# A change to a kernel

A Trainium2 kernel in Tile. Each change is traced through the code before it is run; then its result is given, and at the end why.

## The inputs

From the reference program:

~~~python
D_MODEL = 1024
BATCH = 1
SEQ = 1024
DEPTH = 2
N_META = 16
N_A_LAYERS = DEPTH // 2
N_B_LAYERS = DEPTH - N_A_LAYERS
POOL_WINDOWS = (2, 4, 8, 16)
N_POOL_GROUPS = len(POOL_WINDOWS)
POOL_GROUP_DIM = D_MODEL // N_POOL_GROUPS
HEAD_DIM = 64
N_Q_HEADS = D_MODEL // HEAD_DIM
N_KV_HEADS = max(1, N_Q_HEADS // 8)
GROUP = N_Q_HEADS // N_KV_HEADS
ATTN_DIM = N_Q_HEADS * HEAD_DIM
KV_DIM = N_KV_HEADS * HEAD_DIM
WINDOW = 128
BLOCK = 128
N_BUCKETS = 32
MAX_DISTANCE = 128
D_FF = (((8 * D_MODEL + 2) // 3 + 255) // 256) * 256
EPS = 1e-6
PAD_FRONT = (-N_META) % BLOCK
kernel_name = "yoco_pool_swa_sink_hybrid"
_drawn_inputs = setup_inputs
def setup_inputs(seed: int = 0) -> dict:
    key = jax.random.key(seed)
    ks = jax.random.split(key, 24)
    f32 = jnp.float32
    def nrm(k, shape, scale):
        return jax.random.normal(k, shape, f32) * scale
    def gain(k, shape):
        return jnp.ones(shape, f32) + 0.05 * jax.random.normal(k, shape, f32)
    return {
        "x": nrm(ks[0], (BATCH, SEQ, D_MODEL), 1.0),
        "meta_tokens": nrm(ks[1], (N_META, D_MODEL), 1.0),
        "norm_mix_pre": gain(ks[2], (DEPTH, D_MODEL)),
        "norm_mix_post": gain(ks[3], (DEPTH, D_MODEL)),
        "norm_ffn_pre": gain(ks[4], (DEPTH, D_MODEL)),
        "norm_ffn_post": gain(ks[5], (DEPTH, D_MODEL)),
        "pool_w": nrm(ks[6], (N_A_LAYERS, N_POOL_GROUPS, POOL_GROUP_DIM, POOL_GROUP_DIM), POOL_GROUP_DIM ** -0.5),
        "pool_scale": gain(ks[7], (N_A_LAYERS, D_MODEL)) + 0.05 * jax.random.normal(ks[8], (N_A_LAYERS, D_MODEL), f32),
        "kv_norm": gain(ks[9], (D_MODEL,)),
        "w_k": nrm(ks[10], (D_MODEL, KV_DIM), D_MODEL ** -0.5),
        "b_k": nrm(ks[11], (KV_DIM,), 0.02),
        "w_v": nrm(ks[12], (D_MODEL, KV_DIM), D_MODEL ** -0.5),
        "b_v": nrm(ks[13], (KV_DIM,), 0.02),
        "w_q": nrm(ks[14], (N_B_LAYERS, D_MODEL, ATTN_DIM), D_MODEL ** -0.5),
        "b_q": nrm(ks[15], (N_B_LAYERS, ATTN_DIM), 0.02),
        "w_o": nrm(ks[16], (N_B_LAYERS, ATTN_DIM, D_MODEL), ATTN_DIM ** -0.5),
        "b_o": nrm(ks[17], (N_B_LAYERS, D_MODEL), 0.02),
        "sinks": nrm(ks[18], (N_B_LAYERS, N_Q_HEADS), 0.5),
        "rel_bias": nrm(ks[19], (N_BUCKETS, N_Q_HEADS), 0.3),
        "w_gate_up": nrm(ks[20], (DEPTH, D_MODEL, 2 * D_FF), D_MODEL ** -0.5),
        "w_down": nrm(ks[21], (DEPTH, D_FF, D_MODEL), D_FF ** -0.5),
    }
def setup_inputs(seed=0):
    import zlib
    import numpy as np
    out = dict(_drawn_inputs(seed))
    spreads = {}
    factors = {'b_k': 44.238, 'b_q': 5.253, 'sinks': 8.0}
    for name, (base, spread) in spreads.items():
        noise = np.random.default_rng([zlib.crc32(name.encode()), seed]).standard_normal(out[name].shape)
        drawn = base * np.exp(spread * noise) if base else spread * noise
        out[name] = __import__('jax').numpy.asarray(drawn.astype(out[name].dtype))
    for name, factor in factors.items():
        out[name] = (out[name] * factor).astype(out[name].dtype)
    return out
~~~

## The kernel

This version passes the check below. Parts that the changes do not touch are left out, as marked.

~~~python
import math
from contextlib import ExitStack
import concourse.bass as bass
import concourse.tile as tile
from concourse import mybir
from concourse.masks import make_identity
from concourse._compat import with_exitstack
F32 = mybir.dt.float32
F32R = mybir.dt.float32r
AF = mybir.ActivationFunctionType
ALU = mybir.AluOpType
P = 128
D = 1024
NK = D // P
L = 1040
NMETA = 16
DFF = 2816
NF = DFF // P
NH = 16
EPS = 1e-6
NEG = -1.0e30
WINDOWS = (2, 4, 8, 16)
CA = ((0, 528, 264), (528, 512, 512))
CB = ((16, 512, 512), (528, 512, 512))
C3 = float(3.0 * 2.0 ** (-2.0 / 3.0))
LNA = float(math.log(2.0) / -3.0)
(V_PRE0, V_POST0, V_FPRE0, V_FPOST0, V_KV, V_PRE1, V_POST1, V_FPRE1, V_FPOST1,
 V_SCALE, V_BO, V_BQ) = (8 * i for i in range(12))
V_BK, V_BV, V_SINK, NV = 96, 97, 98, 114
EW = 368
E_FROM, E_TO = 112, 256
BW = 240
WARM = 38
BASES = (0, 240, 480, 720, 800)
SQ_BUFS = 3
TAIL_POOL = ((0, 2, 4, 6), (0, 2, 4, 6), (1, 4))
TAIL_SUMMED = (8, 0)
TAIL_LAG = (1, 5, 0)
TAIL_AHEAD = (0, 0, 1)
SQUARE_DVE = ((0, 1),)
LO_POOL = ((1, 1), (2, 1))
MBAND_ENG = 'vggg'
TAIL = (slice(0, 256), slice(256, 512))
Q_FIRST = (12, 12)
ON_DVE = ("S2", "A22")
AHEAD = 2
FILL = (0.6, 3.8, 0.4)
FILL_S = 2.0
NORM_ENG = 'vvvg'
FILL_0 = (2.0, 4.0)
@with_exitstack
def trunk(ctx, tc, x_tok, x_ch, w_gu, w_dn, w_qkv, w_o, w_pool, vecs, bias, band, mband, out):
    nc = tc.nc
    PSUM = bass.MemoryType.PSUM
    cnt = [0]
    def name(s):
        cnt[0] += 1
        return f"{s}_{cnt[0]}"
    def pool(nm, bufs, side="left", space=None):
        kw = {} if space is None else {"space": space}
        if space is None:
            kw["side"] = side
        return tc.tile_pool(name=nm, bufs=bufs, reuse_waits="tile", **kw)
    dram = ctx.enter_context(tc.tile_pool(name="dram", bufs=1, space=bass.MemoryType.DRAM))
# ... lines 65 to 70 left out
    nrp = ctx.enter_context(pool("nrp", 1))
    ctx.enter_context(tc.manual_schedule(engines={nc.tensor.engine}))
    xs, actd, held_d = {}, {}, {}
    for st in range(3):
        for c in range(2):
            xs[st, c] = dram.tile([P, NK, CA[c][1]], F32, name=f"xs{st}{c}")
    for layer, ch in enumerate((CA, CB)):
        for c in range(2):
            actd[layer, c] = dram.tile([P, NF, ch[c][1]], F32, name=f"act{layer}{c}")
        held_d[layer] = dram.tile([P, Q_FIRST[layer], 2, ch[0][1]], F32, name=f"held{layer}")
    vec = const.tile([P, NV], F32, name="vec")
    nc.sync.dma_start(vec, vecs)
    nvec = const.tile([P, NV], F32, name="nvec")
    nc.vector.tensor_scalar(nvec, vec, -1.0, None, op0=ALU.mult)
    ones = const.tile([P, P], F32, name="ones")
    nc.vector.memset(ones, 1.0 / D)
    ident = const.tile([P, P], F32, name="ident")
    make_identity(nc, ident)
    epsb = const.tile([P, 1], F32, name="epsb")
    nc.vector.memset(epsb, EPS)
    lnab = const.tile([P, 1], F32, name="lnab")
# ... lines 92 to 94 left out
    def step():
        try:
            passed.append(next(background[0]))
        except StopIteration:
            background.pop(0)
            passed.clear()
    def tick(k=1):
        for _ in range(k):
            if background:
                step()
    def drain(mark=None):
        while background and (mark is None or mark not in passed):
            step()
    def push(gen):
        background.append(gen)
        return gen
    def drain_to(gen):
        while any(g is gen for g in background):
            step()
    def lnexp_table(after):
        ld = nc.scalar.preload_act_table_set("natural_log_exp_and_others")
        if after is not None:
            tc.add_manual_dep(ld.ins, after.ins.name,
                              mybir.DependencyInfo(mybir.DependencyClass.NoSync, mybir.DependencyReason.DATA),
                              reason="table for the norm")
        return ld
    def banks_of(newbank, n, s):
        return [(newbank()[:, :s], slice(i, i + s)) for i in range(0, n, s)]
    def mm3(ps, wh, wl, xh, xl, first, last):
        for a, b, st, sp in ((wh, xh, first, False), (wh, xl, False, False), (wl, xh, False, last)):
            for t, sl in ps:
                nc.tensor.matmul(t, a, b[:, sl], start=st, stop=sp)
    def split(hi, lo, src, eng=None):
        nc.scalar.copy(hi, src)
        (eng or nc.vector).tensor_tensor(lo, src, hi.bitcast(F32), op=ALU.subtract)
    def load_w(src, gain=None, pl=None, tag="w8", eng=None):
        w = (pl or wp).tile([P, 2, 1024], F32R, tag=tag, name=name("w8"))
        raw = rawp.tile([P, 1024], F32, tag="raw", name=name("raw"))
        nc.sync.dma_start(raw, src)
        if gain is not None:
            k = gain.shape[-1]
            v = raw.rearrange("p (k n) -> p k n", k=k)
            nc.gpsimd.tensor_tensor(v, v, gain.unsqueeze(2).to_broadcast([P, k, 1024 // k]), op=ALU.mult)
        split(w[:, 0], w[:, 1], raw, eng or nc.gpsimd)
        return w
    def rstd(msrc, n, h, dst, after):
        l = tmp.tile([P, n], F32, tag="sq", name=name("l"), bufs=SQ_BUFS)
        with tc.issue_after(lnexp_table(after).ins):
            for m, sl in msrc:
                nc.scalar.activation(l[:, sl], m, AF.Ln, bias=epsb)
            nc.scalar.activation(l, l, AF.Exp, bias=lnab, scale=-0.5)
        for m, sl in msrc:
            nc.vector.scalar_tensor_tensor(out=h[:, sl], in0=m, scalar=EPS, in1=l[:, sl], op0=ALU.add, op1=ALU.mult)
        nc.vector.tensor_tensor(h, h, l, op=ALU.mult)
        nc.vector.scalar_tensor_tensor(out=dst, in0=h, scalar=-C3, in1=l, op0=ALU.add, op1=ALU.mult)
    def mean_bc(ps, src, first=True, last=True):
        for t, sl in ps:
            mi = nc.tensor.matmul(t, ones, src[:, sl], start=first, stop=last)
        return mi
    class Squares:
        def __init__(self, n, s, newbank, eng=None, summed=None):
            self.n, self.s, self.newbank, self.eng = n, s, newbank, eng
            self.summed = (NK if summed is None else summed) if eng is not None else 0
            self.acc = tmp.tile([P, n], F32, tag="acc", name=name("acc"))
            self.k, self.wait, self.ps = 0, [], None
        def add(self, src):
            if self.summed and self.k == 0:
                nc.scalar.activation(self.acc, src, AF.Square)
            else:
                q = tmp.tile([P, self.n], F32, tag="sq", name=name("sq"), bufs=SQ_BUFS)
                nc.scalar.activation(q, src, AF.Square)
                if self.k < self.summed:
                    self.eng.tensor_tensor(self.acc, self.acc, q, op=ALU.add)
                else:
                    self.wait.append((q, self.k))
# ... lines 170 to 172 left out
        def start(self):
            if self.ps is None:
                self.ps = banks_of(self.newbank, self.n, self.s)
                if self.summed:
                    self.mi = mean_bc(self.ps, self.acc, True, self.summed == NK)
        def pop(self):
            self.start()
            q, k = self.wait.pop(0)
            self.mi = mean_bc(self.ps, q, k == 0, k == NK - 1)
        def mean(self):
            self.start()
            while self.wait:
                self.pop()
            return self.ps, self.mi, self.acc
    def whole(hi, lo):
        return lambda m: (hi[:, m], lo[:, m])
    def halves(t0, t1):
        return lambda m: ((t0, t1)[m // 4][:, m % 4], (t0, t1)[m // 4][:, 4 + m % 4])
    def split_x(dst, m, src, gpre, hi_eng="a"):
        hi, lo = dst(m)
        if gpre is None:
            if hi_eng == "v":
                nc.vector.tensor_copy(hi, src)
            else:
                nc.scalar.copy(hi, src)
            nc.vector.tensor_tensor(lo, src, hi.bitcast(F32), op=ALU.subtract)
        else:
            g = vec[:, gpre + m:gpre + m + 1]
# ... lines 201 to 204 left out
            nc.vector.scalar_tensor_tensor(out=lo, in0=src, scalar=g, in1=hi.bitcast(F32),
                                           op0=ALU.mult, op1=ALU.subtract)
    def follow(ins, prev):
        if prev is not None:
            tc.add_manual_dep(ins.ins, prev.ins.name,
                              mybir.DependencyInfo(mybir.DependencyClass.NoSync, mybir.DependencyReason.DATA),
                              reason="order of the blocks")
    def post_norm(sq, lag, y, cols, gpost, xsrc, xdst, pre_nr=None, nr_out=None, dst=None, gpre=None,
# ... lines 213 to 216 left out
        ps, mi, h = sq.mean()
        R = nrp.tile([P, n], F32, tag="R", name=name("R"))
        if pre_nr is None:
            rstd(ps, n, h, R, mi)
        else:
# ... lines 222 to 224 left out
            mi = nc.vector.tensor_tensor(R, R, pn, op=ALU.mult)
            rstd([(R, slice(0, n))], n, h, R, mi)
            nc.vector.tensor_tensor(R, R, pn, op=ALU.mult)
        for _ in range(lag_r):
# ... lines 229 to 232 left out
        prev, xl, late = None, {}, []
        op = ALU.subtract if pre_nr is None else ALU.add
        pairs = [(k, k + 4) if comb else (2 * k, 2 * k + 1) for k in range(4)]
        sl = [slice(a, b + 1, b - a) for a, b in pairs]
        def finish(z):
            k, i = divmod(z, 2)
# ... lines 239 to 247 left out
            if nr_out is not None:
                sq2.add(x)
            if i:
                nc.sync.dma_start(xdst[:, sl[k], cols], xl[k])
# ... lines 252 to 254 left out
        for z in range(NK):
            k, i = divmod(z, 2)
            m = pairs[k][i]
            if i == 0:
                if res is None:
                    xl[k] = xlp.tile([P, 2, n], F32, tag="xl", name=name("xl"))
# ... lines 261 to 282 left out
    def combine(k, x, gpre, n, X, x0):
        n0 = x0.shape[-1]
        g1 = xlp.tile([P, 2, n0], F32, tag="xl", name=name("g1"))
        g0 = xlp.tile([P, 2, n0], F32, tag="xl", name=name("g0"))
# ... lines 287 to 293 left out
        def out(w, src):
            split(X[w][:, k], X[w][:, 4 + k], src)
        nc.vector.tensor_tensor(g0[:, 0], g1[:, 0], g0[:, 0], op=ALU.subtract)
        out("T1", g0[:, 0])
        nc.vector.tensor_tensor(g1[:, 0], g1[:, 1], g1[:, 0], op=ALU.subtract)
        out("T3", g1[:, 0])
        out("B22", g1[:, 1])
        nc.vector.tensor_tensor(g1[:, 1], g1[:, 1], g0[:, 0], op=ALU.subtract)
        out("T2", g1[:, 1])
        nc.vector.tensor_tensor(g0[:, 1], g0[:, 1], g1[:, 1], op=ALU.subtract)
        out("T4", g0[:, 1])
    def load_x(dst, src, n, gpre, hi_eng="a"):
        for m in range(NK):
            if m % 2 == 0:
                xl = xlp.tile([P, 2, n], F32, tag="xl", name=name("xl"))
                nc.sync.dma_start(xl, src[:, m:m + 2])
            split_x(dst, m, xl[:, m % 2], gpre, hi_eng)
            yield
    def newbig(n, dt=F32R):
        return big.tile([P, NK, n], dt, tag="big", name=name("big"))
    def nr_tile(store, c, n):
        def f():
            store[c] = nrp.tile([P, n], F32, tag=f"nr{c}", name=name("nr"))
            return store[c]
        return f
    def gate_up(layer, chunks, X, nr, bank, extra, before, finish):
# ... lines 320 to 322 left out
        ring = [wp.tile([P, 2, 2, 512], F32R, tag="w8", name=name("ring")) for _ in range(4)]
        slots = [t[:, i] for t in ring for i in range(2)]
        def sv(t):
            return t[:, :n0].rearrange("p (a b) -> p a b", a=ns)
        def prod(b, w, x, first):
            for k in range(4):
                for z, (i, j) in enumerate(((0, 0), (0, 1), (1, 0))):
                    for a in range(ns):
                        nc.tensor.matmul(b[:, a, :s], w[:, i, k * P:k * P + P], X[x][:, 4 * j + k, a * s:a * s + s],
                                         start=first and k == 0 and z == 0, stop=k == 3 and z == 2,
                                         skip_group_check=not first)
                if k % 2:
                    tick()
        def raw_block(q, k2):
            raw = rawp.tile([P, 1024], F32, tag="raw", name=name("raw"))
            nc.sync.dma_start(raw, w_gu[layer, q, k2])
            return raw
        def gate0(b, t):
            nc.vector.tensor_tensor(sv(t), b[:, :, :s], sv(nr[0]), op=ALU.mult)
            nc.scalar.activation(t, t, AF.Silu, scale=-1.0)
# ... lines 343 to 345 left out
        def fetch(q, k2):
            if q < NF:
                if q % 2 == 0:
                    held_raw[q, k2] = raw_block(q, k2)
                else:
                    held_raw[q, k2] = more[:, k2]
                    nc.sync.dma_start(more[:, k2], w_gu[layer, q, k2])
        def raws(q):
            Q = blocks[q]
            if Q.w is None:
                G, U = held_raw.pop((q, 0)), held_raw.pop((q, 1))
                s1, s2 = (tmp.tile([P, 512], F32, tag="sq", name=name(x), bufs=SQ_BUFS) for x in ("s1", "s2"))
                A11, A12, A21, A22 = G[:, :512], G[:, 512:], U[:, :512], U[:, 512:]
                v(s1, A21, A22, op=ALU.add)
                v(A21, A11, A21, op=ALU.subtract)
                v(s2, A22, A21, op=ALU.subtract)
                Q.w = {"A11": A11, "A12": A12, "A22": A22, "S1": s1, "S2": s2, "S3": A21}
            return Q.w
        def operand(q, what):
            src = what() if callable(what) else raws(q)["S2" if what == "S4" else what]
            w = slots[count[0] % len(slots)]
            count[0] += 1
            split(w[:, 0], w[:, 1], src, nc.vector if what in ON_DVE else nc.gpsimd)
            if what == "S2":
                v(src, raws(q)["A12"], src, op=ALU.subtract)
            if what == ("A12" if q >= nfirst else "S2"):
                fetch(q + 2, 0)
            elif what == "A22":
                fetch(q + 2, 1)
            return w
        v = nc.vector.tensor_tensor
        count = [0]
        def run(jobs):
            ready = []
            for t, (_, _, job) in enumerate(jobs):
                while len(ready) < min(len(jobs), t + len(slots) - 1):
                    q, what, _ = jobs[len(ready)]
                    ready.append(operand(q, what))
                job(ready[t])
        def first(qs):
            jobs = []
            def p1(q):
                def job(w):
                    Q = blocks[q] = Block()
                    Q.b = bank()
                    prod(Q.b, w, "B11", True)
                    Q.s1 = tmp.tile([P, n0], F32, tag="tmp", name=name("s1"))
                    nc.scalar.copy(sv(Q.s1), Q.b[:, :, :s])
                    nc.sync.dma_start(held_d[layer][:, q, 0], Q.s1)
                return job
            def p2(q):
                def job(w):
                    Q = blocks[q]
                    prod(Q.b, w, "B21", False)
                    if q == 0:
                        finish()
                    t0 = tmp.tile([P, n0], F32, tag="tmp", name=name("t0"))
                    gate0(Q.b, t0)
                    nc.sync.dma_start(held_d[layer][:, q, 1], t0)
                return job
# ... lines 406 to 411 left out
            def weights(t):
                if t % 2 == 0:
                    pair[0] = rawp.tile([P, 2, 512], F32, tag="raw", name=name("raw"))
                    for i in range(2):
                        q, half, _ = jobs[t + i]
                        nc.sync.dma_start(pair[0][:, i], w_gu[layer, q, 0, :, 512 * half:512 * half + 512])
                return pair[0][:, t % 2]
            return [(q, lambda t=t: weights(t), job) for t, (q, half, job) in enumerate(jobs)]
        def steps(q):
            Q = blocks[q] = Block()
            Q.w, full = None, q >= Q_FIRST[layer]
            def held():
                Q.st = xlp.tile([P, 2, n0], F32, tag="xl", name=name("st"))
                Q.s1, Q.t0 = Q.st[:, 0], Q.st[:, 1]
            def p6(w):
                if not full:
                    held()
                    nc.sync.dma_start(Q.st, held_d[layer][:, q])
                Q.u2 = tmp.tile([P, n0], F32, tag="acc", name=name("u2"))
                Q.u3 = tmp.tile([P, n0], F32, tag="tmp", name=name("u3"))
                Q.b2 = bank()
                prod(Q.b2, w, "T2", True)
                v(sv(Q.u2), Q.b2[:, :, :s], sv(Q.s1), op=ALU.add)
            def p1(w):
                held()
                Q.b1 = bank()
                prod(Q.b1, w, "B11", True)
                nc.scalar.copy(sv(Q.s1), Q.b1[:, :, :s])
            def p2(w):
                prod(Q.b1, w, "B21", False)
                gate0(Q.b1, Q.t0)
            def p5(w):
                Q.b3 = bank()
                prod(Q.b3, w, "T1", True)
                v(sv(Q.u3), Q.b3[:, :, :s], sv(Q.u3), op=ALU.add)
            def p7(w):
                prod(Q.b2, w, "T3", False)
                v(sv(Q.u3), Q.b2[:, :, :s], sv(Q.s1), op=ALU.add)
            def p4(w):
                prod(Q.b2, w, "T4", False)
                v(sv(Q.s1), Q.b2[:, :, :s], sv(Q.s1), op=ALU.add)
                v(Q.s1, Q.s1, Q.t0, op=ALU.mult)
                nc.sync.dma_start(ad[0][:, q], Q.s1)
            def p3(w):
                prod(Q.b3, w, "B22", False)
                v(sv(Q.u2), Q.b3[:, :, :s], sv(Q.u2), op=ALU.add)
                t1, a1 = Q.u2[:, :n1], Q.u3[:, :n1]
                nc.gpsimd.tensor_tensor(t1, t1, nr[1], op=ALU.mult)
                nc.scalar.activation(t1, t1, AF.Silu, scale=-1.0)
                v(a1, a1, t1, op=ALU.mult)
                nc.sync.dma_start(ad[1][:, q], a1)
# ... lines 463 to 473 left out
        more = wp.tile([P, 2, 1024], F32, tag="w8", name=name("more"))
# ... lines 475 to 486 left out
    def down(layer, chunks, passes, newd, wd, a2, ar, done):
        z = [0]
        def wt():
            z[0] += 1
            return (wd if z[0] % 3 == 0 else wp).tile([P, 2, 1024], F32R, tag="w8", name=name("w8"))
        for c, cols, ms, late, latek in passes:
# ... lines 493 to 495 left out
            def mm(m, k):
                if m not in held:
                    held[m] = banks_of(newd, n, s)
                a, w = kept[k]
                o = (m - ms[0]) * P
                mm3(held[m], w[:, 0, o:o + P], w[:, 1, o:o + P], a[:, 0], a[:, 1], k == 0, k == NF - 1)
            for k in range(NF):
                nw = len(ms) * P
                w = wt()
                raw = rawp.tile([P, nw], F32, tag="raw", name=name("raw"))
                nc.sync.dma_start(raw, w_dn[layer, k * P:(k + 1) * P, ms[0] * P:ms[0] * P + nw])
                split(w[:, 0, :nw], w[:, 1, :nw], raw, nc.gpsimd)
                a = a2.tile([P, 2, n], F32R, tag="a2", name=name("a2"))
                at = ar.tile([P, n], F32, tag="ar", name=name("ar"))
# ... lines 510 to 524 left out
    def newbank():
        return cur["bank"]()
    y1p = pool("y1A", 1, "right")
    y1pool = y1p.__enter__()
    with pool("y0A", 1, "right") as y0pool, pool("wdA", 2, "right") as wd, pool("actA", 2) as actp, \
            pool("ppaA", 4, space=PSUM) as ppa, pool("ppdA", 4, space=PSUM) as ppd:
        def newa():
            return ppa.tile([P, 512], F32, tag="a", name=name("a"))
        def newd():
            return ppd.tile([P, 512], F32, tag="d", name=name("d"))
        cur["bank"] = newd
        lnexp_table(None)
        warm = newa()
        for i in range(WARM):
            nc.tensor.matmul(warm[:, :P], ones, ones, start=True, stop=True)
        E = actp.tile([P, 4, EW], F32R, tag="act", name="E")
        nb = 4 * (E_TO - E_FROM)
        first = y0pool.tile([P, nb + 2048], F32, tag="y", name="first")
        Ef = first[:, :nb].rearrange("p (g n) -> p g n", g=4)
        xtb = first[:, nb:].rearrange("p (i n) -> p i n", i=2)
        nc.gpsimd.memset(E.bitcast(F32), 0.0)
        E0 = xlp.tile([P, 4, BW], F32R, tag="xl", name="E0")
        nc.vector.memset(E0.bitcast(F32), 0.0)
        xta = y1pool.tile([P, 4, 1024], F32, tag="y", name="xta")
        M, xb, xt, ph, plo = [], {}, {}, {}, {}
        def token_load(i, h):
            k = 2 * i + h
            t0 = BASES[i] - NMETA + P * h
            xt[i, h] = raw = xta[:, k % 6] if k % 6 < 4 else xtb[:, k % 6 - 4]
            if t0 < 0:
                nc.vector.memset(raw[:NMETA], 0.0)
                nc.sync.dma_start(raw[NMETA:], x_tok[:P - NMETA, :])
            else:
                nc.sync.dma_start(raw, x_tok[t0:t0 + P, :])
        def token_block(i, h):
            xb[i, h] = (wd if i == 0 else wp).tile([P, 2, 1024], F32R, tag="w8", name=name("xr"))
            hi, lo = xb[i, h][:, 0], xb[i, h][:, 1]
            raw = xt[i, h]
            sc = const.tile([P, 4], F32, tag="sc", name=name("sc"), bufs=4)
            if (i, h) in SQUARE_DVE:
                nc.vector.tensor_tensor_reduce(out=hi, in0=raw, in1=raw, scale=1.0, scalar=0.0, op0=ALU.mult,
                                               op1=ALU.add, accum_out=sc[:, 0:1])
            else:
                nc.scalar.activation(hi, raw, AF.Square, accum_out=sc[:, 0:1])
            nc.vector.tensor_scalar(sc[:, 1:2], sc[:, 0:1], 1.0 / D, EPS, op0=ALU.mult, op1=ALU.add)
            nc.scalar.activation(sc[:, 2:3], sc[:, 1:2], AF.Ln)
            nc.scalar.activation(sc[:, 2:3], sc[:, 2:3], AF.Exp, bias=lnab, scale=-0.5)
            nc.vector.tensor_tensor(sc[:, 1:2], sc[:, 1:2], sc[:, 2:3], op=ALU.mult)
            nc.vector.tensor_tensor(sc[:, 1:2], sc[:, 1:2], sc[:, 2:3], op=ALU.mult)
            nc.vector.scalar_tensor_tensor(out=sc[:, 3:4], in0=sc[:, 1:2], scalar=-C3, in1=sc[:, 2:3],
                                           op0=ALU.add, op1=ALU.mult)
            if (i, h) in LO_POOL:
                nc.vector.tensor_scalar(raw, raw, sc[:, 3:4], None, op0=ALU.mult)
# ... lines 578 to 580 left out
            nc.vector.scalar_tensor_tensor(out=lo, in0=raw, scalar=sc[:, 3:4], in1=hi.bitcast(F32),
                                           op0=ALU.mult, op1=ALU.subtract)
        def band_window(i, ticks=False):
            o0, o1 = BASES[i], BASES[i] + BW
            if i == 4:
                o0 += BW - (o1 - BASES[i - 1] - BW)
            for cb in range(NK):
                g, cs = cb // 2, slice(cb * P, (cb + 1) * P)
                ps = newd()[:, :BW]
                terms = []
# ... lines 591 to 593 left out
                if i == 0:
                    x0 = xb[0, 0]
                    terms += [(x0[:32, 0, cs], M[g][:, 0]), (x0[:32, 1, cs], M[g][:, 0]), (x0[:32, 0, cs], M[g][:, 1])]
                for z, (a, b) in enumerate(terms):
                    nc.tensor.matmul(ps, a, b, start=z == 0, stop=z == len(terms) - 1)
                for c in range(2):
                    a, b = max(o0, CA[c][0]), min(o1, CA[c][0] + CA[c][1])
                    if a < b:
                        sl = slice(a - CA[c][0], b - CA[c][0])
                        split(ph[c][:, cb, sl], plo[c][:, cb, sl], ps[:, a - BASES[i]:b - BASES[i]])
                if ticks:
                    tick()
        def pool_linear(c, ph, plo, y, wps, sq):
            _, n, s = CA[c]
            for m in range(NK):
                g, nb = m // 2, m % 2
                ps = banks_of(newa, n, s)
                for kc in range(2):
                    o = ((g % 2) * 2 + kc) * 256 + nb * P
                    w = wps[g // 2]
                    mm3(ps, w[:, 0, o:o + P], w[:, 1, o:o + P], ph[:, 2 * g + kc], plo[:, 2 * g + kc],
                        kc == 0, kc == 1)
                for t, sl in ps:
                    nc.scalar.activation(y[:, m, sl], t, AF.Copy, scale=vec[:, V_SCALE + m:V_SCALE + m + 1])
                sq.add(y[:, m])
                tick()
        for h in range(2):
            token_load(0, h)
        nc.sync.dma_start(Ef, band)
        for q in range(2):
            mf = xlp.tile([32, 2, 2, BW], F32, tag="xl", name=name("mf"))
            nc.sync.dma_start(mf, mband[:, 2 * q:2 * q + 2])
            for g in range(2):
                mr = tmp.tile([32, 2, BW], F32R, tag=("tmp", "acc")[q], name=name("mr"))
# ... lines 628 to 655 left out
        y0 = y0pool.tile([P, NK, 528], F32, tag="y", name="yp0")
        sq = Squares(528, 264, newa, nc.gpsimd)
        pool_linear(0, ph[0], plo[0], y0, wps, sq)
        X = {"B11": newbig(528), "B21": newbig(528)}
        chain[0] = push(post_norm(sq, 4, y0, slice(0, 528), V_POST0, x_ch[:, :, 0:528], xs[0, 0], None,
                                  nr_tile(nr, 0, 528), halves(X["B11"], X["B21"]), V_FPRE0, bank2=newbank, lag_r=5,
                                  lag2=12, hi_eng="v"))
        band_window(3, True)
        band_window(4, True)
        y1 = y1pool.tile([P, NK, 512], F32, tag="y", name="yp1")
# ... lines 666 to 669 left out
    with pool("x2A", 1, "right") as p2, pool("x1A", 1, "right") as p1, pool("x3A", 1, "right") as p3, \
            pool("pguA", 4, space=PSUM) as pgu:
        def bank_a():
            return pgu.tile([P, 2, 512], F32, tag="g", name=name("g"))
        cur["bank"] = lambda: bank_a()[:, 0]
        for t, pl in (("T2", p2), ("T1", p1), ("T3", p3)):
            X[t] = pl.tile([P, NK, 528], F32R, tag="x", name=name(t))
        X["B22"], X["T4"] = newbig(528), newbig(528)
        chain[1] = push(post_norm(sq, 4, y1, slice(0, 512), V_POST0, x_ch[:, :, 528:], xs[0, 1], None,
                                  nr_tile(nr, 1, 512), None, V_FPRE0, pace=4, comb=(X, xs[0, 0])))
        gate_up(0, CA, X, nr, bank_a, lambda: y1pool.tile([P, 4096], F32R, tag="y", name="extra"),
                lambda: None, lambda: drain_to(chain[0]))
    y1p.__exit__(None, None, None)
    with pool("arA", 3, "right") as ar, pool("a2A", 4, "right") as a2, pool("wdA2", 2, "right") as wd, \
            pool("pdnA", 8, space=PSUM) as pdn:
        def newd():
            return pdn.tile([P, 512], F32, tag="d", name=name("d"))
        cur["bank"] = newd
        def done_a(c, cols, ms, held):
            n = CA[c][1]
# ... lines 690 to 698 left out
            for m in ms:
                for i, (t, sl) in enumerate(held[m]):
                    if (m + i) % 2:
                        nc.vector.tensor_copy(y[:, m, sl], t)
                    else:
                        nc.scalar.copy(y[:, m, sl], t)
            for m in ms:
                sqa[c].add(y[:, m])
            if c == 0 and ms[-1] == NK - 1:
                xa[0] = (newbig(n), newbig(n))
                chain[2] = push(post_norm(sqa[0], 1, y, slice(0, n), V_FPOST0, xs[0, 0], xs[1, 0], nr[0],
                                          nr_tile(nra, 0, n), whole(*xa[0]), lag2=100, pace=2))
        down(0, CA, ((0, slice(0, 528), range(4), 0, 1), (0, slice(0, 528), range(4, 8), 0, 1),
                     (1, slice(0, 512), range(8), 2, 3)), newd, wd, a2, ar, done_a)
        drain("x")
    wpb = []
    with pool("wdB", 2, "right") as wd, pool("wpb", 1, "right") as wpb_, pool("att", 2) as att, pool("pp_mm", 3, space=PSUM) as pp_mm, pool("pp_o", 1, space=PSUM) as pp_o, \
# ... lines 716 to 718 left out
        def bank(tag):
            return banks[tag].tile([P, 512], F32, tag=tag, name=name(tag))
        def spare(z):
            return wpb[0] if z else wp
        def newmm():
            return bank("mm")
        def newt():
            return bank("t")
        cur["bank"] = newt
        sqa[1].newbank = newmm
        background.append(post_norm(sqa[1], 2, ya_ffn[1], slice(0, 512), V_FPOST0, xs[0, 1], xs[1, 1], nr[1],
                                    nr_tile(nra, 1, 512), lag2=6))
        KK = big.tile([P, 2, 2, L], F32R, tag="big", name="KK")
        V = att.tile([P, 2, 2, 6 * P], F32R, tag="V", name="V", bufs=1)
        w_order = []
        def w_load():
            if w_order:
                src, g = w_order.pop(0)
                w_ahead.append(load_w(src, None if g is None else vec[:, g:g + NK], wd))
        def w_next():
            w = w_ahead.pop(0)
            w_load()
            return w
        def kv_evac(c, which, i, ps):
            t0, n, s = CA[c]
            sl = slice(i * s, (i + 1) * s)
            gsl = slice(t0 + i * s, t0 + (i + 1) * s)
            if which == 0:
                t = tmp.tile([P, s], F32, tag="tmp", name=name("kt"))
                nc.vector.tensor_tensor(t, ps, nra[c][:, sl], op=ALU.mult)
                nc.vector.tensor_scalar(t, t, nvec[:, V_BK:V_BK + 1], 0.125, op0=ALU.add, op1=ALU.mult)
                for kv in range(2):
                    src = t[64 * kv:64 * kv + 64]
                    own = KK[64 * kv:64 * kv + 64, kv, 0, gsl]
                    nc.scalar.copy(own, src)
                    nc.scalar.copy(KK[64 - 64 * kv:128 - 64 * kv, kv, 0, gsl], src)
                    for q in range(2):
                        nc.vector.tensor_tensor(KK[64 * q:64 * q + 64, kv, 1, gsl], src, own.bitcast(F32),
                                                op=ALU.subtract)
            else:
                if i == 0:
                    vts[c] = att.tile([P, n], F32, tag="vt", name=name("vt"), bufs=1)
                vT = vts[c]
                nc.vector.tensor_tensor(vT[:, sl], ps, nra[c][:, sl], op=ALU.mult)
                nc.scalar.activation(vT[:, sl], vT[:, sl], AF.Identity, scale=-1.0, bias=vec[:, V_BV:V_BV + 1])
        def kv_proj(c):
            t0, n, s = CA[c]
            hi, lo = xa[c]
            held = []
            for which in range(2):
                w = kvw[c, which] if c == 0 else w_next()
                for i in range(n // s):
                    sl = slice(i * s, (i + 1) * s)
                    ps = bank("s" if c == 0 and which == 0 else "mm")[:, :s]
                    for k in range(NK):
                        mm3([(ps, slice(0, s))], w[:, 0, k * P:(k + 1) * P], w[:, 1, k * P:(k + 1) * P],
                            hi[:, k, sl], lo[:, k, sl], k == 0, k == NK - 1)
                        if c == 0 and (2 * which + i, k) == (1, 1):
                            drain_to(chain[2])
                        if k % 4 == 3 and k < NK - 1:
                            yield 12 * s * 0.00042
                    held.append((c, which, i, ps))
                    while held and c in nra:
                        kv_evac(*held.pop(0))
                    yield 12 * s * 0.00042
        vts = {}
        def v_block(c, j):
            a = 0 if j == 0 else NMETA + P * (j - 1)
            rows = NMETA if j == 0 else P
            r = 64 + P * (j % 5)
            ps = bank("t")
            nc.tensor.transpose(ps[:rows, :P], vts[c][:, a - CA[c][0]:a - CA[c][0] + rows], ident)
            pv = ps[:rows, :P].rearrange("p (k d) -> p k d", k=2)
            hv = V[:rows, :, 0, r:r + 64]
            nc.scalar.copy(hv, pv)
            nc.vector.tensor_tensor(V[:rows, :, 1, r:r + 64], pv, hv.bitcast(F32), op=ALU.subtract)
        units = [(c, hg) for c in range(2) for hg in range(4)]
        nu = len(units)
        qs, os_, ya, bs, st, sqo = {}, {}, {}, {}, {}, {}
        def q_proj(u):
            c, hg = units[u]
            hi, lo = xa[c]
            o = NMETA if c == 0 else 0
            sl = slice(o, o + 512)
            q = None
            for j in range(2):
                w = w_next()
                ps = bank("mm")
                for k in range(NK):
                    mm3([(ps, slice(0, 512))], w[:, 0, k * P:(k + 1) * P], w[:, 1, k * P:(k + 1) * P], hi[:, k, sl],
                        lo[:, k, sl], k == 0, k == NK - 1)
                    if k % 2 and k < NK - 1:
                        yield 1.28
                t = tmp.tile([P, 512], F32, tag="tmp", name=name("qt"))
                nc.vector.tensor_tensor(t, ps, nra[c][:, sl], op=ALU.mult)
                if q is None:
                    qs[u] = q = spare(u in (2, 4, 6)).tile([P, 4, 512], F32R, tag="w8", name=name("qs"))
                m = 2 * hg + j
                for e in range(2):
                    hs, ls = slice(64 * e, 64 * e + 64), slice(64 - 64 * e, 128 - 64 * e)
                    nb = nvec[hs, V_BQ + m:V_BQ + m + 1]
                    nc.scalar.activation(q[hs, 2 * j + e], t[hs], AF.Identity, bias=nb)
                    nc.vector.scalar_tensor_tensor(out=q[ls, 2 * j + e], in0=t[hs], scalar=nb,
                                                   in1=q[hs, 2 * j + e].bitcast(F32), op0=ALU.add, op1=ALU.subtract)
                yield 1.28
        def o_proj(u):
            c, hg = units[u]
            if hg == 0:
                ya[c] = newbig(512, F32)
            o, y = os_[u], ya[c]
            if hg == 3:
                sqo[c] = Squares(512, 512, newmm, nc.vector)
            for half in range(2):
                w = w_next()
                for i in range(4):
                    m = 4 * half + i
                    ps = bank("mm")
                    for j in range(2):
                        ws = slice((4 * j + i) * P, (4 * j + i + 1) * P)
                        mm3([(ps, slice(0, 512))], w[:, 0, ws], w[:, 1, ws], o[:, 0, j], o[:, 1, j], j == 0, j == 1)
                    if hg == 0:
                        nc.scalar.activation(y[:, m], ps, AF.Identity, bias=vec[:, V_BO + m:V_BO + m + 1])
                    else:
                        nc.vector.tensor_tensor(y[:, m], ps, y[:, m], op=ALU.add)
                    if hg == 3:
                        sqo[c].add(y[:, m])
                    yield 1.28
            if u == 3:
                background.append(post_norm(sqo[0], 2, ya[0], slice(0, 512), V_POST1, *res[0], None,
                                            nr_tile(nr, 0, 512), lag2=20))
        def window(blk):
            u, b = divmod(blk, 4)
            c, hg = units[u]
            g = 4 * c + b
            q0 = NMETA + P * g
            w0, nw = (0, 144) if g == 0 else (q0 - P, 256)
            return u, b, c, hg, g, w0, nw
        def scores(blk):
            u, b, c, hg, g, w0, nw = window(blk)
            kv = hg // 2
            q, bt = qs[u], bs[u]
            p = att.tile([P, 4, 256], F32, tag="p", name=name("p"), bufs=AHEAD + 1)
            sm = att.tile([P, 5, 4], F32, tag="sm", name=name("sm"), bufs=4)
            mx, nm, su, es, ri = (sm[:, i] for i in range(5))
            sk = vec[:, V_SINK + 4 * hg:V_SINK + 4 * hg + 4]
            for j in range(2):
                ps = bank("s")
                for e in range(2):
                    hd = 2 * j + e
                    for hl in range(2):
                        nc.tensor.matmul(ps[:, 256 * e:256 * e + nw], q[:, hd, P * b:P * b + P],
                                         KK[:, kv, hl, w0:w0 + nw], start=hl == 0, stop=hl == 1)
                for e in range(2):
                    hd = 2 * j + e
                    nc.vector.tensor_tensor_reduce(out=p[:, hd, :nw], in0=ps[:, 256 * e:256 * e + nw],
                                                   in1=bt[:, hd, 256 - nw:], scale=1.0,
                                                   scalar=NEG, op0=ALU.add, op1=ALU.max,
                                                   accum_out=mx[:, hd:hd + 1])
            nc.vector.tensor_tensor(mx, mx, sk, op=ALU.max)
            nc.vector.tensor_scalar(nm, mx, -1.0, None, op0=ALU.mult)
            nc.vector.tensor_tensor(es, sk, nm, op=ALU.add)
            for hd in range(4):
                nc.scalar.activation(p[:, hd, :nw], p[:, hd, :nw], AF.Exp, bias=nm[:, hd:hd + 1],
                                     accum_out=su[:, hd:hd + 1])
            nc.scalar.activation(es, es, AF.Exp)
            nc.vector.tensor_tensor(su, su, es, op=ALU.add)
            nc.vector.reciprocal(ri, su)
            for hd in range(4):
                if NORM_ENG[hd] == "a":
                    nc.scalar.activation(p[:, hd, :nw], p[:, hd, :nw], AF.Copy, scale=ri[:, hd:hd + 1])
                else:
                    e = nc.vector if NORM_ENG[hd] == "v" else nc.gpsimd
                    e.tensor_scalar(p[:, hd, :nw], p[:, hd, :nw], ri[:, hd:hd + 1], None, op0=ALU.mult)
            st[blk] = p
        def probs_t(blk):
            u, b, c, hg, g, w0, nw = window(blk)
            p = st.pop(blk)
            pT = (wpb[0] if wpb else wp).tile([P, 2, 2, 512], F32R, tag="pT" if wpb else "w8", name=name("pT"))
            for k, (r, o) in enumerate(((nw - P, 0), (P, nw - P))):
                ps = bank("t")
                for i, hd in enumerate((0, 2, 1, 3)):
                    nc.tensor.transpose(ps[:r, i * P:(i + 1) * P], p[:, hd, o:o + r], ident)
                split(pT[:r, 0, k], pT[:r, 1, k], ps[:r])
            st[blk] = pT
        def weighted(blk):
            u, b, c, hg, g, w0, nw = window(blk)
            kv = hg // 2
            pT = st.pop(blk)
            po = bank("o")
            i = 0
            for k in range(2):
                r = (nw - P, P)[k]
                vb = (g + k) % 5
                for e in range(2):
                    vo = 64 + P * vb if e == 0 else P * vb
                    es_ = slice(256 * e, 256 * e + 256)
                    for vh, ph_ in ((0, 0), (0, 1), (1, 0)):
                        nc.tensor.matmul(po[:, :256], V[:r, kv, vh, vo:vo + P], pT[:r, ph_, k, es_],
                                         start=i == 0, stop=i == 11)
                        i += 1
            if b == 0:
                os_[u] = spare(u == 7).tile([P, 2, 2, 512], F32R, tag="w8", name=name("oT"))
            o = os_[u]
            pv = po[:, :256].rearrange("p (j t) -> p j t", j=2)
            hv = o[:, 0, :, P * b:P * b + P]
            nc.scalar.copy(hv, pv)
            nc.vector.tensor_tensor(o[:, 1, :, P * b:P * b + P], pv, hv.bitcast(F32), op=ALU.subtract)
        res = [(xs[1, 0][:, :, NMETA:], xs[2, 0][:, :, NMETA:]), (xs[1, 1], xs[2, 1])]
        fillers = []
        credit = [0.0]
        def fill(t):
            credit[0] += t
            while credit[0] > 0 and fillers:
                try:
                    credit[0] -= next(fillers[0])
                    tick()
                except StopIteration:
                    fillers.pop(0)
            credit[0] = min(credit[0], 0.0)
        def bias_load(u):
            bs[u] = att.tile([P, 4, 256], F32, tag="bias", name=name("bias"))
            hg = units[u][1]
            nc.sync.dma_start(bs[u], bias[:, 4 * hg:4 * hg + 4, :])
        bias_load(0)
        bias_load(1)
        order = {0: ("q1", "q2"), 1: ("q3", "o0"), 2: ("k1", "q4", "o1"), 3: ("q5", "o2"), 4: ("q6", "o3"),
                 5: ("q7", "o4"), 6: ("o5",), 7: ("o6",)}
        for f in [f for u in range(nu) for f in order[u]] + ["o7"]:
            hg = units[int(f[1])][1]
            for i in range(2):
                w_order.append({"q": (w_qkv[2 * hg + i], V_PRE1), "o": (w_o[2 * hg + i], None),
                                "k": (w_qkv[8 + i], V_KV)}[f[0]])
        w_load()
        def first_v():
            for hl in range(2):
                nc.gpsimd.memset(V[:, :, hl].rearrange("p k (a b) -> p k a b", b=P)[:, :, :, 0:64].bitcast(F32), 0.0)
            for j, t in enumerate(q_proj(0)):
                if 0 < j < 6:
                    v_block(0, j - 1)
                yield t
# ... lines 959 to 967 left out
        for u in range(nu):
            for b in range(4):
# ... lines 970 to 982 left out
                if blk == 28:
                    drain()
                    X = {"B11": newbig(512), "B21": newbig(512)}
# ... lines 986 to 999 left out
    with pool("x2B", 1, "right") as p2, pool("x1B", 1, "right") as p1, pool("x3B", 1, "right") as p3, \
            pool("x4B", 1, "right") as p4, pool("pguB", 8, space=PSUM) as pgu:
        def bank_b():
            return pgu.tile([P, 1, 512], F32, tag="g", name=name("g"))
        cur["bank"] = lambda: bank_b()[:, 0]
        for t, pl in (("T2", p2), ("T1", p1), ("T3", p3), ("T4", p4)):
            X[t] = pl.tile([P, NK, 512], F32R, tag="x", name=name(t))
        X["B22"] = newbig(512)
        sqo[1].newbank = newbank
        chain[1] = push(post_norm(sqo[1], 2, ya[1], slice(0, 512), V_POST1, *res[1], None, nr_tile(nr, 1, 512),
                                  None, V_FPRE1, bank2=newbank, pace=4, comb=(X, res[0][1])))
        gate_up(1, CB, X, nr, bank_b, lambda: newbig(512).rearrange("p a b -> p (a b)"),
                lambda: None, lambda: None)
    with pool("arB", 3, "right") as ar, pool("a2B", 4, "right") as a2, pool("wdB2", 2, "right") as wd, \
            pool("pdnB", 8, space=PSUM) as pdn:
        def newd():
            return pdn.tile([P, 512], F32, tag="d", name=name("d"))
        cur["bank"] = newd
        yb, rx, sqb = {}, {}, {}
        def done_b(c, cols, ms, held):
# ... lines 1020 to 1024 left out
            parts = (cols,) if c == 0 else TAIL
            for j, part in enumerate(parts):
                i, n = c + j, part.stop - part.start
                if i not in sqb:
                    sqb[i] = Squares(n, n, newbank, nc.vector if i < 2 else nc.gpsimd, (8, 4, 4)[i])
                for m in ms:
# ... lines 1031 to 1033 left out
                    else:
                        nc.scalar.copy(y[:, m, part], t[:, part])
                    sqb[i].add(y[:, m, part])
                if ms[-1] == NK - 1:
                    background.append(post_norm(sqb[i], TAIL_LAG[i], y, part, V_FPOST1, None, o, nr[c], res=rx[c],
                                                on_pool=TAIL_POOL[i], ahead=TAIL_AHEAD[i]))
            if c and ms[-1] == NK - 1:
                drain()
        down(1, CB, ((0, slice(0, 512), range(8), 0, 1), (1, slice(0, 512), range(4), 0, 1),
                     (1, slice(0, 512), range(4, 8), 0, 1)), newd, wd, a2, ar, done_b)
        drain()
def _bucket(d):
    if d < 16:
        return d
    v = math.log(d / 16.0) / math.log(8.0) * 16.0
    return min(31, 16 + int(v))
def _shape_constants():
    import numpy as np
    band = np.zeros((P, 4, E_TO - E_FROM), np.float32)
    mband = np.zeros((32, 4, 2, BW), np.float32)
    for gi, w in enumerate(WINDOWS):
        for t in range(P):
            x = P + t - NMETA - E_FROM
            band[t, gi, x:x + w] = -1.0 / w
            band[t, gi, x] += 1.0
        more = np.zeros((32, BW), np.float64)
# ... lines 1060 to 1068 left out
def kernel(**inputs):
# ... lines 1070 to 1072 left out
    I = {k: np.asarray(v) for k, v in inputs.items()}
    c = np.ascontiguousarray
    hs = np.concatenate([I["meta_tokens"], I["x"][0]], axis=0)
    band, mband = _shape_constants()
    def col(v):
        return v.reshape(-1, P).T
    vecs = np.concatenate(
        [col(I["norm_mix_pre"][0]), col(I["norm_mix_post"][0]), col(I["norm_ffn_pre"][0]), col(I["norm_ffn_post"][0]),
         col(I["kv_norm"]), col(I["norm_mix_pre"][1]), col(I["norm_mix_post"][1]), col(I["norm_ffn_pre"][1]),
         col(I["norm_ffn_post"][1]), col(I["pool_scale"][0]), col(I["b_o"][0]), col(I["b_q"][0]),
         col(I["b_k"]), col(I["b_v"]), np.tile(I["sinks"][0][None, :], (P, 1))], axis=1)
    def kblocks(w):
        n = w.shape[1] // P
        return c(w.reshape(NK, P, n, P).transpose(2, 1, 0, 3).reshape(n, P, NK * P))
# ... lines 1087 to 1093 left out
    bk = np.array([_bucket(int(v)) for v in range(P)])[np.clip(d, 0, P - 1)]
    bias = np.where(ok[:, None, :], I["rel_bias"][bk].transpose(0, 2, 1), np.float32(NEG))
    arrays = {
        "x_tok": hs, "x_ch": hs.T.reshape(NK, P, L).transpose(1, 0, 2), "w_gu": w_gu, "w_dn": I["w_down"],
        "w_qkv": w_qkv, "w_o": w_o, "w_pool": w_pool, "vecs": vecs, "bias": bias, "band": band,
        "mband": mband,
    }
    arrays = {k: c(v, dtype=np.float32) for k, v in arrays.items()}
    nc = _bacc.Bacc("TRN2", target_bir_lowering=False, num_devices=1)
    args = [nc.dram_tensor(k, v.shape, mybir.dt.from_np(v.dtype), kind="ExternalInput").ap() for k, v in arrays.items()]
    args.append(nc.dram_tensor("out", (P, NK, 1024), F32, kind="ExternalOutput").ap())
# ... lines 1105 to 1110 left out
~~~

## The check

Each version is built for the chip and then run in the instruction-level simulator with its race detector on. The run must end, and the outputs must be finite and agree with the reference within bounds. A version can fail by a data race, a semaphore race, a deadlock, NaN or inf, wrong values, a read of memory that it has not written, or a refusal by the build. The simulator fills memory that was never written with NaN and refuses most reads of bytes that still belong to an earlier tile. Tile gives a tile its slot at its first write; tiles of one tag take their slots in the order in which the code first writes them, while other ready work may be reordered; a deadlock over slots is found when the kernel is built.

## Change 1, to the kernel above

~~~diff
--- before.py
+++ after.py
@@ -814,12 +814,10 @@
                 if q is None:
                     qs[u] = q = spare(u in (2, 4, 6)).tile([P, 4, 512], F32R, tag="w8", name=name("qs"))
                 m = 2 * hg + j
-                for e in range(2):
-                    hs, ls = slice(64 * e, 64 * e + 64), slice(64 - 64 * e, 128 - 64 * e)
-                    nb = nvec[hs, V_BQ + m:V_BQ + m + 1]
-                    nc.scalar.activation(q[hs, 2 * j + e], t[hs], AF.Identity, bias=nb)
-                    nc.vector.scalar_tensor_tensor(out=q[ls, 2 * j + e], in0=t[hs], scalar=nb,
-                                                   in1=q[hs, 2 * j + e].bitcast(F32), op0=ALU.add, op1=ALU.subtract)
+                nb = nvec[:, V_BQ + m:V_BQ + m + 1]
+                nc.scalar.activation(q[:, j], t, AF.Identity, bias=nb)
+                nc.vector.scalar_tensor_tensor(out=q[:, 2 + j], in0=t, scalar=nb, in1=q[:, j].bitcast(F32),
+                                               op0=ALU.add, op1=ALU.subtract)
                 yield 1.28
         def o_proj(u):
             c, hg = units[u]
@@ -864,10 +862,10 @@
             for j in range(2):
                 ps = bank("s")
                 for e in range(2):
-                    hd = 2 * j + e
-                    for hl in range(2):
-                        nc.tensor.matmul(ps[:, 256 * e:256 * e + nw], q[:, hd, P * b:P * b + P],
-                                         KK[:, kv, hl, w0:w0 + nw], start=hl == 0, stop=hl == 1)
+                    hs = slice(64 * e, 64 * e + 64)
+                    for z, (ql, kl) in enumerate(((0, 0), (0, 1), (1, 0))):
+                        nc.tensor.matmul(ps[:, 256 * e:256 * e + nw], q[hs, 2 * ql + j, P * b:P * b + P],
+                                         KK[hs, kv, kl, w0:w0 + nw], start=z == 0, stop=z == 2)
                 for e in range(2):
                     hd = 2 * j + e
                     nc.vector.tensor_tensor_reduce(out=p[:, hd, :nw], in0=ps[:, 256 * e:256 * e + nw],
~~~

### Trace

1. The diff, hunk by hunk.
- Hunk 1 (`q_proj`): the loop over `e` goes. One ScalarE activation writes `q[:, j]` and one VectorE `scalar_tensor_tensor` writes `q[:, 2 + j]`, both over 128 partitions. It touches `q` (tag "w8", [P, 4, 512] F32R), `t` (tag "tmp") and `nvec`.
- Hunk 2 (`scores`): each head's two matmuls over 128 partitions become three over the 64 partitions `hs`. It touches `q`, `KK` and the PSUM tile `ps` of tag "s", columns `256 * e` to `256 * e + nw`.

2. Hunk 1, layout. `t` holds block `m = 2 * hg + j`: partitions 0-63 are head 2m, partitions 64-127 are head 2m+1.
- Before: slot `2 * j + e` held the head's hi part on partitions `hs` and its lo part on the other half `ls`.
- After: j = 0 writes slot 0 (hi) and slot 2 (lo); j = 1 writes slot 1 (hi) and slot 3 (lo).
- Is any slot left unwritten? All four are written over 128 partitions and 512 columns. The tile's shape and tag are unchanged, so space does not grow.

3. Hunk 1, operands. `nb = nvec[:, V_BQ + m:V_BQ + m + 1]` with V_BQ = 88. For hg = 0, j = 0 this is column 88; for hg = 3, j = 1, m = 7 and the column is 95, below V_BK = 96. `col(I["b_q"][0])` puts bias element 128m + p on partition p, matching the partitions of `t`.
- The VectorE instruction has `in0=t`, `in1=q[:, j]` and the pointer scalar `nb`, all in SBUF and all starting at partition 0. The Trainium skill, "VectorE: DVE Perf Modes", warns of two SBUF inputs starting in different quadrants; these start in the same one.
- The value is (t + nb) − hi, the same lo part as before.

4. Hunk 1, neighbours and removed waits. The removed block had no explicit waits. `t` is written by `nc.vector.tensor_tensor(t, ps, nra[c][:, sl], op=ALU.mult)`, read by the activation, then read by VectorE together with `q[:, j]`. These are read-after-write pairs on pool tiles, from which Tile derives semaphores. The first write to `q` is still the ScalarE activation at j = 0, at the same place in the generator, so the slot order of tag "w8" stands.

5. Hunk 2, indices into `q`. The slot is `2 * ql + j`.
- j = 0: z = 0, 1 read slot 0 and z = 2 reads slot 2.
- j = 1: z = 0, 1 read slot 1 and z = 2 reads slot 3.
- These are hi, hi, lo of block j, as written in step 2. Partitions `hs` select head `2 * j + e` of the unit, the `hd` that the following `tensor_tensor_reduce` uses for `p`, `bt` and `mx`. Columns `P * b` run 0-127 up to 384-511, inside 512.

6. Hunk 2, who writes `KK[hs, kv, kl]`? In `kv_evac`, `own = KK[64 * kv:64 * kv + 64, kv, 0, gsl]` and `KK[64 - 64 * kv:128 - 64 * kv, kv, 0, gsl]` both receive `src`, so hi sits on both halves. The loop `for q in range(2)` writes lo to both halves of `KK[.., kv, 1, gsl]`. Either value of `e` finds K for group `kv`.
- blk 0: g = 0, w0 = 0, nw = 144.
- blk 16: u = 4, g = 4, q0 = 528, w0 = 400, columns 400-655.
- blk 31: g = 7, q0 = 912, w0 = 784, columns 784-1039, inside L = 1040.
- The column ranges equal the old ones, and the old matmuls read all 128 partitions of them; the new reads are subsets of written bytes.

7. Values. The old sum was (qh + ql)(kh + kl). The new sum is qh·kh + qh·kl + ql·kh. The dropped term ql·kl is a product of two rounding residues, second order even with `b_k` scaled by 44.238. It is too small to move the softmax measurably.

8. Accumulation flags. Both heads share one tile `[P, 512]` F32, 2048 bytes per partition, one bank. For e = 0, z = 0 starts the group and z = 2 stops it; e = 1 then starts at column 256. Are two groups open at once? In program order the first closes before the second opens. A start clears the written-bits of the bank but leaves data, so columns 0-255 keep their finished sum, provided the e = 0 writes have landed before the e = 1 start acts. That proviso goes to step 10.

9. Legality of the 64-partition matmul. Both operands start at partition `64 * e`, 0 or 64, with K = 64. The stationary operand is [64, 128], the moving one [64, nw] with nw ≤ 256, and the output covers PSUM partitions 0-127. The row position matches both operands' start partition and the column position is 0. Nothing printed makes a single instruction illegal.

10. Neighbours on TensorE. Start partition 0 places e = 0 in row tile (0, 0); start partition 64 places e = 1 in row tile (64, 0). Before the change every score matmul used all 128 rows, one tile. Now consecutive instructions are:
- `matmul(ps[:, 0:nw], q[0:64, 2 + j, ..], KK[0:64, kv, 0, ..], stop=True)`
- `matmul(ps[:, 256:256 + nw], q[64:128, j, ..], KK[64:128, kv, 0, ..], start=True)`

Can they write the bank at the same time? The Trainium skill, "TensorE: Matmul & The Clock Gate", states that matmuls start and end in program order, but that those in distinct row groups run concurrently, starting about 4 ns apart. Each streams 144 or 256 columns, far longer than 4 ns, so they overlap. Both write all four quadrants of the same bank.

The Trainium skill, "PSUM — Partial Sum Buffer", states that different row tiles must not access one bank together, that software has to synchronise them, and that disjoint columns still collide.

11. Does anything order the pair? No instruction stands between them: the `tensor_tensor_reduce` loop follows both heads, and `scores` has no `tick()` there. The column ranges are disjoint, so no data dependency links them. Tile gives two TensorE instructions queue order only, and `tc.manual_schedule(engines={nc.tensor.engine})` covers the same engine. `ps = bank("s")` is taken once per `j`, so the two row tiles share one tile. The diff adds no dependency. The conflict is met at blk 0, j = 0: columns 0-143 from rows 0-63 against columns 256-399 from rows 64-127, and again twice per block.

12. Remaining places. The reduce reads `ps` after both groups; Tile orders VectorE behind TensorE on the bank. Successive `j` take separate live tiles. The driver loop calling `scores` and the definition of `banks` are left out; the verdict does not rest on them.

13. Weighing. Layout, indices, written bytes and values close in steps 2-9. The one open fault is the pair of unsynchronised TensorE writes from row tiles 0 and 64 into one PSUM bank, present in program order on every schedule and reached at the first `scores` call. A refusal at build time ranks below it, since no printed line shows such a check. The forecast is a failure by PSUM bank conflict, reported as a data race.

Verdict before the run: it fails with a data race (chance of passing: 14 in 100).

### Result

The version failed with a data race.

~~~text
PsumBankConflict: PSUM bank conflict (core 0): PE WRITE(s_789_8730) and the earlier PE WRITE(s_789_8730) both use PSUM bank 4, partitions 0-31, and nothing orders them: the earlier instruction is PE instruction #5821 and engine PE is only synchronized with PE instructions through #5780. PSUM collision: two Tensor Engine matmuls from different row tiles (stationary operands at SBUF partitions 0 and 64, tiling mode 64x128) write the same PSUM bank quadrant (partitions 0-127 and 0-127) without ordering. The PE array runs different row tiles of one tiling mode concurrently; on trn2 this is NRT error 1004 (PSUM_COLLISION) at 4 or more fp32 columns per matmul and silently wrong sums at 1-2 columns.
Prior Instruction I-8733 :  PE Matmult wait:S[DVE_49]>=681 out=[dt.float32@s_789_8730_set:[[512, 128], [1, 144]]] in=[dt.float32r@KK_8399_set:[[4160, 64], [1, 144]], dt.float32r@qs_770_8633_set+1024:[[2048, 64], [1, 128]]] start_tensor_calc=False stop_tensor_calc=True tile_size=(64, 128) tile_position=(0, 0) 
Current Instruction I-8734 :  PE Matmult out=[dt.float32@s_789_8730_set+256:[[512, 128], [1, 144]]] in=[dt.float32r@KK_8399_set+266240:[[4160, 64], [1, 144]], dt.float32r@qs_770_8633_set+131072:[[2048, 64], [1, 128]]] start_tensor_calc=True stop_tensor_calc=False tile_size=(64, 128) tile_position=(64, 0) 
~~~

## Trying a fix

Step 10 of the trace found this fault. In the message, `s_789_8730` is the one `ps` of `bank("s")`; I-8733 is e = 0 at `tile_position=(0, 0)`, I-8734 is e = 1 at (64, 0), offset 256, both in PSUM bank 4. A repair has to give each row tile its own PSUM tile.

~~~diff
--- before.py
+++ after.py
@@ -860,14 +860,14 @@
             mx, nm, su, es, ri = (sm[:, i] for i in range(5))
             sk = vec[:, V_SINK + 4 * hg:V_SINK + 4 * hg + 4]
-            for j in range(2):
+            for e in range(2):
                 ps = bank("s")
-                for e in range(2):
-                    hs = slice(64 * e, 64 * e + 64)
+                hs = slice(64 * e, 64 * e + 64)
+                for j in range(2):
                     for z, (ql, kl) in enumerate(((0, 0), (0, 1), (1, 0))):
-                        nc.tensor.matmul(ps[:, 256 * e:256 * e + nw], q[hs, 2 * ql + j, P * b:P * b + P],
+                        nc.tensor.matmul(ps[:, 256 * j:256 * j + nw], q[hs, 2 * ql + j, P * b:P * b + P],
                                          KK[hs, kv, kl, w0:w0 + nw], start=z == 0, stop=z == 2)
-                for e in range(2):
+                for j in range(2):
                     hd = 2 * j + e
-                    nc.vector.tensor_tensor_reduce(out=p[:, hd, :nw], in0=ps[:, 256 * e:256 * e + nw],
+                    nc.vector.tensor_tensor_reduce(out=p[:, hd, :nw], in0=ps[:, 256 * j:256 * j + nw],
                                                    in1=bt[:, hd, 256 - nw:], scale=1.0,
                                                    scalar=NEG, op0=ALU.add, op1=ALU.max,
~~~

With `e` outermost, each `ps` receives matmuls from one row tile only, and its two groups follow each other in queue order. A block still takes two tiles of tag "s", so PSUM does not grow; a reused slot waits for the reduces, which waited for the matmuls. Head `2 * j + e` still meets its own `p`, `bt` and `mx`. The remaining risk is a fault past the first `scores` call that the stop hid, which weighs little. Chance of passing: 90 in 100.

The patched version passed the check.

The run confirms that the regrouped `scores` meets the bounds in the simulator with no bank conflict; the patched version was not run on a chip. The patch cures the fault: each row tile writes its own bank, with no added wait. Separate tiles are one repair and not the only one, although the try says "has to": a semaphore wait that puts one row tile's write after the other's completion would also satisfy the rule. All of the change's packing and its three products stay. Matmuls of the two heads in a pair no longer alternate, so fewer neighbouring instructions come from different row tiles and can overlap.

## Why change 1 failed

The deciding rule is the PSUM rule cited in step 10, and the message agrees: different row tiles of one tiling mode run concurrently and must not write one bank × quadrant without ordering. The first kernel also put two heads in one bank, but its operands spanned all 128 partitions, a single row tile, where queue order is enough.

The fault would show on a chip too, by that page: error 1004 at 4 or more fp32 columns (not run).

The trace in hindsight. Steps 10 and 11 decided it and hold.

The result settles step 9 and the ranking in step 13: the build accepted the 64-partition matmuls. Step 7 gave no figure for the dropped ql·kl term; the patched version keeps the same three products and met the bounds in the simulator. The placement "blk 0, j = 0" in step 11 rested on the left-out driver loop. The message fits it: the 144 columns show g = 0, and the offset `+1024` of I-8733, slot 2 · 512 + 0, shows j = 0 and b = 0. It does not single out blk 0: g = 0 also holds at blk 4, 8 and 12, and the `KK` operand without an offset, which means kv = 0, still leaves blk 0 or 4.

To carry over. When a change cuts matmul operands to partition slices that start at different rows, such as 0 and 64, check which PSUM tile each slice writes. Different row tiles of one tiling mode that share a bank × quadrant can collide even on disjoint columns, and queue order on TensorE does not separate them; separate banks or a wait on completion does.
